# A change to a kernel

A Trainium2 kernel in Tile. Each change is traced through the code before it is run; then its result is given, and at the end why.

## The inputs

From the reference program:

~~~python
D_MODEL = 1024
BATCH = 1
SEQ = 1024
DEPTH = 2
GRID_W = 64
CTX_LEN = 256
N_MIXERS = 2
RET_HEADS = 4
RET_QK_DIM = D_MODEL // RET_HEADS
RET_V_DIM = 2 * D_MODEL // RET_HEADS
RET_CHUNK = 128
DECAY_EXP_FWD = 5.0
DECAY_EXP_BWD = 5.5
ROPE_BASE = 10000.0
CONV_WIDTH = 3
FFN_HIDDEN = -(-8 * D_MODEL // (3 * 256)) * 256
N_RET_LAYERS = (DEPTH + N_MIXERS - 1) // N_MIXERS
N_CONV_LAYERS = DEPTH // N_MIXERS
EPS = 1e-6
kernel_name = "hybrid_retention_shortconv_dit"
_drawn_inputs = setup_inputs
def setup_inputs(seed: int = 0) -> dict:
    key = jax.random.key(seed)
    ks = jax.random.split(key, 20)
    D, F = D_MODEL, FFN_HIDDEN
    nrm = jax.random.normal
    f32 = jnp.float32
    return {
        "x": nrm(ks[0], (BATCH, SEQ, D), f32),
        "c": nrm(ks[1], (BATCH, D), f32),
        "ctx": nrm(ks[2], (BATCH, CTX_LEN, D), f32),
        "c_ctx": nrm(ks[3], (D,), f32),
        "ada_w": nrm(ks[4], (DEPTH, D, 6 * D), f32) * (0.5 * D ** -0.5),
        "ada_b": nrm(ks[5], (DEPTH, 6 * D), f32) * 0.02,
        "norm_mix": 1.0 + 0.02 * nrm(ks[6], (DEPTH, D), f32),
        "norm_ffn": 1.0 + 0.02 * nrm(ks[7], (DEPTH, D), f32),
        "ret_w_qkvg": nrm(ks[8], (N_RET_LAYERS, D, 6 * D), f32) * D ** -0.5,
        "ret_w_o": nrm(ks[9], (N_RET_LAYERS, 2 * D, D), f32) * (2 * D) ** -0.5,
        "conv_w_in": nrm(ks[10], (N_CONV_LAYERS, D, 3 * D), f32) * D ** -0.5,
        "conv_w": nrm(ks[11], (N_CONV_LAYERS, CONV_WIDTH, D), f32) * CONV_WIDTH ** -0.5,
        "conv_w_out": nrm(ks[12], (N_CONV_LAYERS, D, D), f32) * D ** -0.5,
        "ffn_w1": nrm(ks[13], (DEPTH, D, F), f32) * D ** -0.5,
        "ffn_w3": nrm(ks[14], (DEPTH, D, F), f32) * D ** -0.5,
        "ffn_w2": nrm(ks[15], (DEPTH, F, D), f32) * F ** -0.5,
        "final_norm": 1.0 + 0.02 * nrm(ks[16], (D,), f32),
    }
def setup_inputs(seed=0):
    import zlib
    import numpy as np
    out = dict(_drawn_inputs(seed))
    spreads = {}
    factors = {'norm_mix': 3.885, 'norm_ffn': 6.457, 'final_norm': 2.85}
    for name, (base, spread) in spreads.items():
        noise = np.random.default_rng([zlib.crc32(name.encode()), seed]).standard_normal(out[name].shape)
        drawn = base * np.exp(spread * noise) if base else spread * noise
        out[name] = __import__('jax').numpy.asarray(drawn.astype(out[name].dtype))
    for name, factor in factors.items():
        out[name] = (out[name] * factor).astype(out[name].dtype)
    return out
~~~

## The kernel

This version passes the check below. Parts that the changes do not touch are left out, as marked.

~~~python
from collections import deque
from contextlib import ExitStack
import numpy as np
import concourse.bass as bass
import concourse.tile as tile
from concourse import mybir
from concourse._compat import with_exitstack
from concourse.masks import make_identity
F32 = mybir.dt.float32
F32R = mybir.dt.float32r
I32 = mybir.dt.int32
AF = mybir.ActivationFunctionType
ALU = mybir.AluOpType
P = 128
D = 1024
T = 1024
CTX = 256
TB = 512
NTB = T // TB
KT = D // P
HEADS = 4
DK = 256
DV = 512
NCH = T // P
NCX = CTX // P
FH = 2816
FT = FH // P
EPS = 1e-6
OT = HEADS * DV // P
ADA = ((0, 2), (0, 4), (0, 3), (0, 5), (1, 1), (1, 0), (1, 2), (1, 4), (1, 3), (1, 5))
C_ADAB = 0
C_NMIX = 96
C_NFFN = 112
C_FIN = 128
C_CONV = 136
N_COLS = 160
N_UNITS = 38
N_EXTRA = 6
N_TILES = 12
W_AHEAD = 8
G_AHEAD = 3
ADA_EARLY = 42
@with_exitstack
def hybrid_kernel(ctx: ExitStack, tc: tile.TileContext, a: dict):
    nc = tc.nc
    const = ctx.enter_context(tc.tile_pool(name="const", bufs=1))
    up = ctx.enter_context(tc.tile_pool(name="up", bufs=N_UNITS))
    tp = ctx.enter_context(tc.tile_pool(name="tp", bufs=N_TILES))
    sm = ctx.enter_context(tc.tile_pool(name="sm", bufs=4))
    dr = ctx.enter_context(tc.tile_pool(name="dr", bufs=1, space=bass.MemoryType.DRAM))
    pp = ctx.enter_context(
        tc.tile_pool(name="pp", bufs=8, space=bass.MemoryType.PSUM, reuse_waits="tile")
    )
    def unit():
        return up.tile([P, 2, 512], F32R, tag="u", name="u")
    def raw():
        return up.tile([P, 1024], F32, tag="u", name="raw")
    def ttile():
        return tp.tile([P, 512], F32, tag="t", name="tt")
    first_phase = ExitStack()
    extra = {"e": first_phase.enter_context(tc.tile_pool(name="ep", bufs=N_EXTRA))}
    def raw2():
        return extra["e"].tile([P, 1024], F32, tag="e", name="raw2")
    def next_phase():
        first_phase.close()
        extra["l"] = ctx.enter_context(tc.tile_pool(name="lp", bufs=2 * N_EXTRA))
    def ttile2():
        return extra["l"].tile([P, 512], F32, tag="l", name="t2")
    def bank():
        return pp.tile([P, 512], F32, tag="p", name="ps")
    cols = const.tile([P, N_COLS], F32, name="cols")
    nc.sync.dma_start(cols, a["cols"])
    cc = const.tile([P, KT, 2], F32, name="cc")
    nc.sync.dma_start(cc, a["cc"])
    sc = const.tile([P, KT, 2], F32, name="sc")
    nc.scalar.activation(sc, cc, AF.Silu)
    ident = const.tile([P, P], F32, name="ident")
    make_identity(nc, ident)
    ones = const.tile([P, P], F32, name="ones")
    nc.vector.memset(ones, 1.0)
    hooks = deque()
    def nothing():
        pass
    def unit_done(n=1):
        for _ in range(n):
            if hooks:
                work = hooks.popleft()
                work()
                if work is nothing:
                    return
    def flush():
        while hooks:
            hooks.popleft()()
    def split(dst_hi, dst_lo, src, eng=None):
        nc.scalar.copy(dst_hi, src)
        (eng or nc.vector).tensor_sub(dst_lo, src, dst_hi.bitcast(F32))
    def mm3(ps, w_hi, w_lo, x_hi, x_lo, first, last, group=True):
        kw = {} if group else {"skip_group_check": True}
        nc.tensor.matmul(ps, w_hi, x_lo, start=first, stop=False, **kw)
        nc.tensor.matmul(ps, w_lo, x_hi, start=False, stop=False, **kw)
        nc.tensor.matmul(ps, w_hi, x_hi, start=False, stop=last, **kw)
    def rsqrt(dst, v, n):
        s = sm.tile([P, 8], I32, tag="rs_i", name="rs_i")
# ... lines 104 to 109 left out
        for _ in range(3):
            u = sm.tile([P, 8], F32, tag="rs_u", name="rs_u")
# ... lines 112 to 118 left out
    def to_scale(s, gain):
        nc.vector.scalar_tensor_tensor(s, s, 1.0, gain, op0=ALU.add, op1=ALU.mult)
    def ada_raw(b):
        out = []
        for half in range(2):
            r = raw()
            nc.sync.dma_start(r, a["ada_w"][b, :, half * 1024 : (half + 1) * 1024])
            out += [r[:, k * 256 : (k + 1) * 256] for k in range(4)]
        return out
    mods = {k: const.tile([P, KT], F32, name=f"ada_{k[0]}_{k[1]}") for k in ADA}
    gains = {(0, 4): C_NFFN, (1, 1): C_NMIX + 8, (1, 4): C_NFFN + 8}
    c_row = const.tile([P, D], F32, name="c_row")
    ada_w, ada_sums = {}, {}
    def ada_load(t):
        if t < ADA_EARLY:
            r = raw()
            ada_w[t] = [r[:, :512], r[:, 512:]]
            nc.sync.dma_start(r, a["ada_t"][t])
        elif t < len(ADA) * KT:
            ada_w[t] = [ttile2(), ttile2()]
            for e in range(2):
                nc.sync.dma_start(ada_w[t][e], a["ada_t"][t][:, e * 512 : (e + 1) * 512])
    def ada_start():
        nc.sync.dma_start(c_row, a["c_row"].to_broadcast([P, D]))
        nc.scalar.activation(c_row, c_row, AF.Silu)
        ada_load(0)
        ada_load(1)
    def ada_next():
# ... lines 147 to 153 left out
        if ct == 0:
            ada_sums[i, n] = sm.tile([P, 2, KT], F32, tag="ada", name="ada")
# ... lines 156 to 169 left out
    def until(ready):
        while not ready():
            hooks.popleft()()
    def urgent(work):
        hooks.extendleft(reversed(work))
    def ada_both(i, chunk, mid=nothing):
# ... lines 176 to 194 left out
        out = const.tile([P, KT, 2], F32, name=f"adab_{i}_{chunk}")
# ... lines 196 to 200 left out
        return out
    def sq_add(acc, h, first, n=512, eng=nc.vector):
        if first:
            nc.scalar.activation(acc[:, :n], h, AF.Square)
        else:
            s = ttile()
            nc.scalar.activation(s[:, :n], h, AF.Square)
            eng.tensor_tensor(acc[:, :n], acc[:, :n], s[:, :n], op=ALU.add)
    def rstd(acc, nb, ps):
        for j in range(nb):
            nc.tensor.matmul(
                ps[:, j : j + 1], acc[:, j * P : (j + 1) * P], ones[:, 0:1],
                start=True, stop=True,
            )
        v = sm.tile([P, 8], F32, tag="rs_v", name="rs_v")
        nc.vector.tensor_scalar(
            v[:, :nb], ps[:, :nb], 1.0 / D, EPS, op0=ALU.mult, op1=ALU.add
        )
        y = sm.tile([P, 8], F32, tag="rs_y", name="rs_y")
        rsqrt(y[:, :nb], v[:, :nb], nb)
        return y
    def rstd_diag(acc, n):
        nb = n // P
        y = rstd(acc, nb, bank())
        dg = ttile()
        for j in range(nb):
            nc.vector.tensor_scalar(
                dg[:, j * P : (j + 1) * P], ident, y[:, j : j + 1], None, op0=ALU.mult
            )
        return dg
    def spread(dg, n):
        rb = bank()
        nc.tensor.matmul(rb[:, :n], ones, dg[:, :n], start=True, stop=True)
        return rb
    def modulated(dst_hi, dst_lo, h, s, sh, rb, n, eng=None):
        nc.vector.scalar_tensor_tensor(
            h, h, s, rb[:, :n], op0=ALU.mult, op1=ALU.mult
        )
        if eng is None:
            nc.scalar.activation(dst_hi, h, AF.Identity, bias=sh)
            nc.vector.scalar_tensor_tensor(
                dst_lo, h, sh, dst_hi.bitcast(F32), op0=ALU.add, op1=ALU.subtract
            )
        else:
            nc.scalar.activation(h, h, AF.Identity, bias=sh)
            split(dst_hi, dst_lo, h, eng)
    def load_raw(src, nk, alloc=raw):
        out = []
        for j in range(2):
            r = alloc()
            nc.sync.dma_start(r[:, : nk * P], src[:, j * nk * P : (j + 1) * nk * P])
            out.append(r)
        return out
# ... lines 254 to 256 left out
        def part(j, kt, n):
            if room[1] == 4:
                room[:] = unit(), 0
            u, used = room
            s = slice(used * P, (used + n) * P)
            split(u[:, 0, s], u[:, 1, s], raws[j][:, kt * P : (kt + n) * P])
            for k in range(n):
                c = slice((used + k) * P, (used + k + 1) * P)
                out[kt + k, j] = (u[:, 0, c], u[:, 1, c])
            room[1] += n
# ... lines 267 to 277 left out
    def load_pair(src, nk):
        out = {}
        for step in pair_steps(out, src, nk):
            step()
        return out
    def grouped(steps, n):
        def run(i):
            for step in steps[i : i + n]:
                step()
        return [lambda i=i: run(i) for i in range(0, len(steps), n)]
    def product(xs, w, nk, tb, j):
        ps = bank()
        for kt in range(nk):
            x = xs[kt, tb]
            mm3(ps, *w[kt, j], x[:, 0], x[:, 1], kt == 0, kt == nk - 1)
        return ps
    def linear(xs, nk, blocks, order, pops):
        ws = {}
        def weights(n):
            if n < len(blocks) and n not in ws:
                src = blocks[n][0]
                ws[n] = src if isinstance(src, dict) else load_pair(src, nk)
        weights(0)
        for tb in order:
# ... lines 302 to 308 left out
    def in_parts(src):
        u = unit()
        split(u[:, 0], u[:, 1], src)
        return u
    S_X = {1: (0, 0), 2: (1, 0), 3: (1, 1)}
    S_ALL = range(1, 8)
    S_AHEAD = 4
    def x_parts(xc, n, kt, t):
        u = unit()
        split(u[:, 0], u[:, 1], t)
        xc[n][kt] = u
    def x_sums(xc, b, kt):
        x11, x12, x21, x22 = (b[kt + 4 * i, j] for i in range(2) for j in range(2))
        def step(n, dst, p, q):
            nc.vector.tensor_sub(dst, p, q)
            x_parts(xc, n, kt, dst)
        def seven():
            nc.vector.tensor_sub(x21, x21, x12)
            step(7, x12, x12, x11)
# ... lines 328 to 332 left out
        }
    def winograd(xc, blocks, tail, alloc=raw, order=(0, 1), also=nothing):
        seq = [(0, 2), (0, 1)]
        for p in range(len(blocks)):
# ... lines 337 to 339 left out
        def load(p, j):
            if p < len(blocks):
                r = alloc()
                nc.sync.dma_start(r, blocks[p][0][:, j * 1024 : (j + 1) * 1024])
                raws[p] = [*raws.get(p, ()), r[:, :512], r[:, 512:]]
# ... lines 345 to 365 left out
        def loads():
            load(0, 0)
            load(0, 1)
        ahead = [loads] + [lambda i=i: weight(i) for i in range(S_AHEAD)]
        return ahead, lambda: winograd_products(xc, blocks, tail, seq, ws, weight, order, also)
    def winograd_products(xc, blocks, tail, seq, ws, weight, order, also):
        banks, m = {}, {}
        for i, (p, n) in enumerate(seq):
# ... lines 374 to 409 left out
    def spilled(name, *counts, shape=(P, 512)):
        if not counts:
            return dr.tile(list(shape), F32, name=name)
        return [spilled(f"{name}_{i}", *counts[1:], shape=shape) for i in range(counts[0])]
# ... lines 414 to 422 left out
    def piece(src):
        out = []
        for e in range(2):
            r = raw2()
            nc.sync.dma_start(r, src[:, e * 1024 : (e + 1) * 1024])
            out += [r[:, :512], r[:, 512:]]
        return out
# ... lines 430 to 433 left out
    acc = ttile()
    for kt, h in enumerate(ch):
# ... lines 436 to 442 left out
    def ctx_load(n):
        if n < 2 * len(ctx_blocks):
            c_raws[n] = piece(ctx_blocks[n // 2][n % 2])
    def ctx_weight(b, kt):
        if b < len(ctx_blocks):
            c_ws[b, kt] = in_parts(c_raws[2 * b + kt // 4][kt % 4])
    def middle():
        rb = spread(box["dg"], CTX)
        for kt, h in enumerate(ch):
            nc.vector.scalar_tensor_tensor(
                h, h, s1[:, kt, 1:2], rb[:, :CTX], op0=ALU.mult, op1=ALU.mult
            )
        ctx_load(0)
        ctx_load(1)
        for kt in range(4):
            ctx_weight(0, kt)
    sh1 = ada_both(0, 0, middle)
    ac = {}
    for kt, h in enumerate(ch):
# ... lines 462 to 472 left out
    def load_x(tb):
        for kt in range(KT):
            nc.sync.dma_start(xt[kt, tb], a["xT"][kt, tb])
    def x_hooks(tb):
        box = {}
        def sq(k2):
            if k2 == 0:
                box["acc"] = ttile()
            for kt in (2 * k2, 2 * k2 + 1):
                sq_add(box["acc"], xt[kt, tb], kt == 0, TB, nc.gpsimd)
        def diag():
            box["dg"] = rstd_diag(box["acc"], TB)
        def mod(k2):
            if k2 == 0:
                box["rb"] = spread(box["dg"], TB)
            for kt in (2 * k2, 2 * k2 + 1):
                h = xt[kt, tb]
                nc.vector.scalar_tensor_tensor(
                    h, h, s1[:, kt, 0:1], box["rb"], op0=ALU.mult, op1=ALU.mult
                )
                nc.scalar.activation(h, h, AF.Identity, bias=sh1[:, kt, 0:1])
# ... lines 494 to 498 left out
    def x_operand(n, kt):
        if n in S_X:
            i, j = S_X[n]
            x_parts(xc, n, kt, xt[kt + 4 * i, j])
            return
        if kt not in x_made:
            x_made[kt] = x_sums(xc, xt, kt)
        x_made[kt][n]()
    def operand_hooks(n):
        return [lambda kt=kt: x_operand(n, kt) for kt in range(4)]
    kdec = const.tile([P, HEADS, NCH + NCX, 2], F32, name="kdec")
    nc.scalar.dma_start(kdec, a["kdec"])
    odec = const.tile([P, HEADS, 2], F32, name="odec")
# ... lines 512 to 518 left out
    ss = [sm.tile([P, NCH], F32, name=f"ss{h}", bufs=1) for h in range(HEADS)]
    ys = [sm.tile([P, NCH], F32, name=f"ys{h}", bufs=1) for h in range(HEADS)]
    def chunk(n, d):
        return NCH + n if n < NCX else (n - NCX if d == 0 else NCH + NCX - 1 - n)
    def get(key, src):
        if key not in loaded:
            t = ttile2() if key[0] in roomy else ttile()
            nc.sync.dma_start(t, src)
            loaded[key] = t
    def load_update(h, n, d):
        c = chunk(n, d)
        get(("k", h, c // 2, d), k_d[h][c // 2])
        get(("v", h, c), v_d[h][c])
    def load_read(h, n, d):
        c = chunk(n, d)
        for m in range(2):
            get(("q", h, c // 4, m), q_d[h][m][c // 4])
        if d == 0:
            get(("s", h, c // 4), s_d[h][c // 4])
            get(("v", h, c), v_d[h][c])
    def value(h, c):
        if (h, c) not in vs:
            v = loaded["v", h, c]
            t = unit()
            nc.scalar.copy(t[:, 0], v)
            nc.gpsimd.tensor_sub(t[:, 1], v, t[:, 0].bitcast(F32))
            vs[h, c] = t
    def prepare_update(h, n, d):
        c = chunk(n, d)
        k = loaded["k", h, c // 2, d][:, (c % 2) * DK : (c % 2 + 1) * DK]
        kd = kdec[:, h, c, d : d + 1]
        pool, tag = (up, "u") if h == 0 and n <= NCX else (tp, "t")
        t = pool.tile([P, 2, DK], F32R, tag=tag, name="kh")
        nc.scalar.activation(t[:, 0], k, AF.Copy, scale=kd)
        nc.vector.scalar_tensor_tensor(
            t[:, 1], k, kd, t[:, 0].bitcast(F32), op0=ALU.mult, op1=ALU.subtract
        )
        kh[h, n, d] = t
        value(h, c)
    def prepare_read(h, n, d):
        if d == 0:
            value(h, chunk(n, d))
    def prepare_queries(h, n, d):
        c = chunk(n, d)
        if (h, c // 4) not in qh:
            qh[h, c // 4] = []
            for m in range(2):
                t = unit()
                split(t[:, 0], t[:, 1], loaded["q", h, c // 4, m])
                qh[h, c // 4].append(t)
        if d == 0 and (h, c // 4) not in sh:
            t = unit()
            split(t[:, 0], t[:, 1], loaded["s", h, c // 4])
            sh[h, c // 4] = t
    def update(h, n, d):
        c = chunk(n, d)
        if n == 0:
            st[d] = [bank(), bank()]
        v, k = vs[h, c], kh[h, n, d]
        for m in range(2):
            mm3(
                st[d][m], k[:, 0, m * P : (m + 1) * P], k[:, 1, m * P : (m + 1) * P],
                v[:, 0], v[:, 1], n == 0, True, n == 0,
            )
        if n >= NCX - 1:
            f = float(np.exp((n - NCX + 1) * P * lg[h][d]))
            s_hl[d] = []
            for m in range(2):
                s = unit()
                nc.scalar.activation(s[:, 0], st[d][m], AF.Copy, scale=f)
                nc.vector.scalar_tensor_tensor(
                    s[:, 1], st[d][m], f, s[:, 0].bitcast(F32),
                    op0=ALU.mult, op1=ALU.subtract,
                )
                s_hl[d].append(s)
# ... lines 594 to 596 left out
        t0 = slice((c % 4) * P, (c % 4 + 1) * P)
# ... lines 598 to 615 left out
        nc.scalar.activation(sq, o, AF.Square, accum_out=ss[h][:, c : c + 1])
    def rms(h):
        vv = sm.tile([P, 8], F32, tag="rs_v", name="rs_v")
        nc.vector.tensor_scalar(vv, ss[h], 1.0 / DV, EPS, op0=ALU.mult, op1=ALU.add)
        rsqrt(ys[h], vv, NCH)
    def gate(h, c):
        if c < NCH:
            gt = ttile()
            nc.sync.dma_start(gt, g_d[h][c])
            gates[h, c] = gt
# ... lines 626 to 639 left out
    def o_finish():
        while o_late:
            o_late.pop()()
# ... lines 643 to 651 left out
        def part(*k):
            return o_parts[p, *k, c4 // 2]
        def store(dst, src):
            if c4 % 2:
                nc.gpsimd.dma_start(dst[:, c4 - 1 : c4 + 1].rearrange("p c x -> p (c x)"), src)
# ... lines 657 to 681 left out
    def ahead(i, on_read, on_update, d):
        if i < len(seq):
            if seq[i][0] is not None:
                on_read(*seq[i][0], d)
            for u in seq[i][1]:
                on_update(*u, d)
    roomy = ["v", "k"]
    def start():
        for i in range(3):
            for d in range(2):
                ahead(i, load_read, load_update, d)
        for d in range(2):
            ahead(0, prepare_read, prepare_update, d)
        roomy.remove("k")
    def no_update(h, n, d):
        pass
    def ctx_out(b, t, ps):
        out = ttile()
        nc.scalar.copy(out, ps)
        if b >= 2:
            nc.scalar.dma_start(v_d[b - 2][NCH + t], out)
            return
        for e in range(2):
            nc.scalar.dma_start(
                k_d[2 * b + e][NCH // 2][:, t * DK : (t + 1) * DK], out[:, e * DK : (e + 1) * DK]
            )
# ... lines 708 to 711 left out
        for kt in range(4, KT):
# ... lines 713 to 729 left out
    T_ORDER = (2, 1, 5, 6, 7, 4, 3)
    T_PIECE = {2: ("12",), 1: ("11",), 5: ("21", "22")}
# ... lines 732 to 734 left out
        def load_piece(p, name):
            raws[p, name] = piece(blocks[p][0][int(name[0]) - 1, int(name[1]) - 1])
        def load(i):
            if i < len(seq):
                p, n = seq[i]
                for name in T_PIECE.get(n, ()):
                    load_piece(p, name)
            if 2 <= i < len(seq) + 2 and seq[i - 2][1] == 6:
                load_piece(seq[i - 2][0], "12")
# ... lines 744 to 760 left out
        def loads():
            load(0)
            load(1)
        ahead = [loads] + [lambda kt=kt: weight(0, kt) for kt in range(4)]
        return ahead, lambda at={}: by_tokens_products(blocks, seq, ws, load, weight, at)
    def by_tokens_products(blocks, seq, ws, load, weight, at):
        banks, m = {}, {}
        for i, (p, n) in enumerate(seq):
            if i in at:
                at[i]()
            load(i + 2)
            until(lambda: len(xc[n]) == 4 and len(ws) >= 4)
            consume = blocks[p][1]
            w = [ws.pop((i, kt)) for kt in range(4)]
            for t in range(4):
                weight(i + 1, t)
                first = n in (1, 2, 5)
                where = {2: "b", 5: "c", 3: "c"}.get(n, "a"), t
                if first:
                    banks[where] = bank()
                ps = banks[where]
                for kt in range(4):
                    x = xc[n][kt][:, :, t * P : (t + 1) * P]
                    mm3(
                        ps, x[:, 0], x[:, 1], w[kt][:, 0], w[kt][:, 1],
                        first and kt == 0, kt == 3, False,
                    )
                if n in (2, 6, 7):
                    m[n, t] = ttile()
                    nc.scalar.copy(m[n, t], ps)
                if n in (1, 3):
                    r = m.pop((2 if n == 1 else 6, t))
                    nc.vector.tensor_add(r, r, ps)
                    consume(0, t if n == 1 else 4 + t, r, True)
                if n == 7:
                    r = m.pop((7, t))
                    nc.vector.tensor_add(r, r, banks["c", t])
                    consume(1, 4 + t, r, True)
                if n == 4:
                    consume(1, t, ps, False)
                unit_done()
                if t % 2:
                    blocks[p][2]()
    def turned(h, c0, k2):
        ps = bank()
        for e in range(2):
            for m in range(2):
                o = e * DK + m * P
                nc.tensor.transpose(ps[:, o : o + P], k2[m][:, e * P : (e + 1) * P], ident)
        t = ttile()
        nc.scalar.copy(t, ps)
        nc.scalar.dma_start(k_d[h][c0 // 2], t)
    def scores(h, tb, qs, ks):
        ps = bank()
        for c in range(4):
            o = c * P
# ... lines 817 to 822 left out
        nc.vector.tensor_tensor(
            t.rearrange("p (c i) -> p c i", c=4), ps.rearrange("p (c i) -> p c i", c=4),
            mask[:, h].unsqueeze(1).to_broadcast([P, 4, P]), op=ALU.mult,
        )
        nc.scalar.dma_start(s_d[h][tb], t)
    rope = {}
    def load_rope():
        rope["t"] = [raw(), raw()]
        for e in range(2):
            nc.scalar.dma_start(rope["t"][e], a["rope"][:, e])
        mask_t = ttile()
        nc.scalar.dma_start(mask_t, a["mask"])
        rope["mask"] = mask_t.rearrange("p (h i) -> p h i", h=HEADS)
    def rotary(alloc, done):
        early = {}
        def consume(j, tb, ps, own):
            if tb not in early:
                early[tb] = ps
                return
            cos, sin = (r[:, tb * TB : (tb + 1) * TB] for r in rope["t"])
            x = early.pop(tb)
            first, other = (sin, cos) if j == 0 else (cos, sin)
            r, c = alloc(), ttile()
            out = [r[:, :TB], r[:, TB:]]
            nc.gpsimd.tensor_tensor(out[0], x, first, op=ALU.mult)
            nc.gpsimd.tensor_tensor(x, x, other, op=ALU.mult)
            nc.vector.tensor_tensor(c, ps, sin if j else cos, op=ALU.mult)
            nc.vector.tensor_tensor(out[1], ps, cos if j else sin, op=ALU.mult)
            def sums():
                if j:
                    nc.vector.tensor_sub(out[0], out[0], c)
                else:
                    nc.vector.tensor_sub(out[0], c, out[0])
                nc.vector.tensor_add(out[1], out[1], x)
                done(tb, out)
            urgent([nothing, sums])
# ... lines 859 to 861 left out
        def queries(tb, out):
            qs[tb] = out
            for m in range(2):
                nc.scalar.dma_start(q_d[h][m][tb], out[m])
        def keys(tb, ks):
            def both():
                for e in range(2):
                    turned(h, tb * 4 + e * 2, [k[:, e * 2 * P : (e + 1) * 2 * P] for k in ks])
            hooks.extend([lambda: scores(h, tb, qs[tb], ks), both])
# ... lines 871 to 874 left out
    def valued(p):
        def consume(j, c, ps, own):
            t = ps
            if not own:
                t = ttile()
                nc.scalar.copy(t, ps)
            nc.scalar.dma_start(v_d[2 * p + j][c], t)
        return consume
    def gated(p):
        def consume(j, c, ps, own):
            t = ps if own else ttile()
            nc.scalar.activation(t, ps, AF.Silu)
            nc.scalar.dma_start(g_d[2 * p + j][c], t)
        return consume
# ... lines 889 to 901 left out
    g_ahead, g_products = by_tokens([(a["w_g"][p], gated(p), ada_next) for p in range(2)])
    last = 2 * len(T_ORDER) - 1
    def close():
        next_phase()
        start()
    ctx_layer(v_ahead)
    hooks.append(ada_start)
    v_products({last - 1: load_rope, last: lambda: urgent(qk_ahead)})
    mask = rope["mask"]
    qk_products()
    rope.clear()
    g_products({last: close})
    H = {}
    D_OUT = {1: (0, 0), 5: (1, 1), 6: (0, 1), 3: (0, 1), 7: (1, 1), 2: (0, 0), 4: (1, 0)}
    D_AHEAD = 3
    D_LOADS = 3
    D_FIRST = (1, 5, 6)
    def down(src, nh, w, gate, residual, order, consume, then=(), last=False):
        seq = [(n, i) for n in (1, 5, 6, 3, 7, 4, 2) for i in range(nh)]
        wr, ws, xl, xs, accs = {}, {}, {}, {}, {}
        def w_load(k, half):
            if k not in wr:
                wr[k] = raw()
            c = slice(half * 512, (half + 1) * 512)
            nc.sync.dma_start(wr[k][:, c], w[k][:, c])
        def w_add(i):
            nc.gpsimd.dma_start(wr[i][:, 512:], w[nh + i][:, 512:], accum_op=ALU.add)
        loaded = [0]
        def x_loads(end, must=False):
            while loaded[0] < min(end, len(seq)):
                m = loaded[0]
                if src(*seq[m]) is None:
                    if not must:
                        return
                    until(lambda: src(*seq[m]) is not None)
                xl[m] = ttile()
                dst, x = xl[m], src(*seq[m])
                if len(x.shape) == 3:
                    dst = dst.rearrange("p (c t) -> p c t", c=4)
                nc.sync.dma_start(dst, x)
                loaded[0] += 1
        def operands(m):
            x_loads(m + 1, True)
            x_loads(m + 1 + D_LOADS)
            if m >= len(seq):
                return
            n, i = seq[m]
            xs[m] = in_parts(xl.pop(m))
            wa, wc = wr[i][:, :512], wr[i][:, 512:]
            if n != 1:
                wb, wd = wr[nh + i][:, :512], wr[nh + i][:, 512:]
            if n == 6:
                nc.vector.tensor_sub(wc, wc, wa)
            if n in (3, 7):
                t = ttile()
                nc.vector.tensor_sub(t, wb if n == 3 else wd, wc)
            else:
                t = wa if n == 1 else {5: wc, 6: wc, 2: wb, 4: wd}[n]
            ws[m] = in_parts(t)
        def load_h():
            for kt in range(4, KT):
                H[kt, order[0]] = ttile2()
                nc.sync.dma_start(H[kt, order[0]], residual(kt, order[0]))
        def update(n, kt, tb, ps):
            g = gate[:, kt : kt + 1]
            if n in D_FIRST:
                h = H[kt, tb] = ttile() if n == 1 else ttile2()
                nc.scalar.activation(h, ps, AF.Copy, scale=g)
                nc.gpsimd.dma_start(h, residual(kt, tb), accum_op=ALU.add)
            else:
                h = H[kt, tb]
                nc.vector.scalar_tensor_tensor(h, ps, g, h, op0=ALU.mult, op1=ALU.add)
        def norm_steps(tb):
            box = {}
            def diag():
                box["dg"] = rstd_diag(accs[tb], TB)
            def bank_of(i, step):
                if i == 0:
                    box["rb"] = spread(box["dg"], TB)
                step(box["rb"])
            return [diag, nothing] + [lambda i=i, f=f: bank_of(i, f) for i, f in enumerate(consume(tb))]
        def complete(kt, tb):
            h = H[kt, tb]
            new = tb not in accs
            if new:
                accs[tb] = ttile()
            sq_add(accs[tb], h, new)
            if not last:
                nc.scalar.dma_start(h_d[kt][tb], h)
        ahead = [lambda i=i: w_load(i, 0) for i in range(nh)]
        ahead[3:3] = [lambda: x_loads(D_LOADS)]
        ahead += [lambda m=m: operands(m) for m in range(D_AHEAD)]
        def step(ps, c, w, x, first, end):
            k = slice(c * P, (c + 1) * P)
            mm3(ps, w[:, 0, k], w[:, 1, k], x[:, 0], x[:, 1], first, end, False)
        def run():
            banks, kept = {}, []
            def finished(n, c, ps):
                j, r = D_OUT[n]
                kt, tb = 4 * j + c, order[r]
                update(n, kt, tb, ps)
                if n in (3, 7, 2, 4):
                    complete(kt, tb)
            for m, (n, i) in enumerate(seq):
                which = "A" if n in (1, 6, 7, 4) else "B"
                if i == 0:
                    if n == 7:
                        load_h()
                    if n == 5:
                        until(lambda: src(2, nh - 1) is not None)
                    if n in (1, 5, 2):
                        banks[which] = [bank() for _ in range(4)]
                    if n == 4:
                        hooks.extend(then[:1])
                        hooks.extend(norm_steps(order[1]))
                        hooks.extend(then[1:])
                    if n == 2 and last:
                        hooks.extend(
                            f for kt in range(4, KT)
                            for f in (lambda kt=kt: result_tile(kt), lambda kt=kt: result_turn(kt))
                        )
                if n == 1:
                    w_load(i, 1)
                    w_load(nh + i, 1)
                    w_add(i)
                if n == 6:
                    w_load(nh + i, 0)
                until(lambda: m in ws)
                operands(m + D_AHEAD)
                w, x = ws.pop(m), xs.pop(m)
                held = last and n == 2
                if held:
                    kept.append((w, x))
                for c in range(3 if held else 4):
                    step(banks[which][c], c, w, x, n in (1, 5, 2) and i == 0, i == nh - 1)
                if i == nh - 1:
                    for c in range(3 if held else 4):
                        finished(n, c, banks[which][c])
                unit_done(2 if n in (1, 2, 4) or nh == 4 else 1)
            if last:
                flush()
                for kt in range(3):
                    result_tile(kt)
                for i, (w, x) in enumerate(kept):
                    step(banks["B"][3], 3, w, x, i == 0, i == nh - 1)
                    if i >= nh - 6 and i % 2:
                        result_turn((i - nh + 6) // 2, range(3))
                finished(2, 3, banks["B"][3])
                result_tile(3)
                result_turn(3, range(3))
                result_end(accs[order[0]])
            else:
                hooks.extend(norm_steps(order[0]))
        return ahead, run
    def h_of(kt, tb):
        return h_d[kt][tb]
    def x_steps(n_pairs):
        parts, have = {}, set()
        def put(n, pr, t):
            (nc.scalar if n < 4 else nc.gpsimd).dma_start(x_d[n - 1][pr], t)
            have.add((n, pr))
        def take(pr, i, j, t):
            parts[pr, i, j] = t
            if (i, j) != (0, 1):
                put({(0, 0): 1, (1, 0): 2, (1, 1): 3}[i, j], pr, t)
            if all((pr, i, j) in parts for i in range(2) for j in range(2)):
                x11, x12, x21, x22 = (parts.pop((pr, i, j)) for i in range(2) for j in range(2))
                t2, t4 = [], []
                def one():
                    nc.vector.tensor_sub(x12, x12, x11)
                    put(5, pr, x12)
                    t2.append(ttile2())
                    nc.vector.tensor_sub(t2[0], x22, x12)
                    put(6, pr, t2[0])
                def two():
                    nc.vector.tensor_sub(x11, t2[0], x11)
                    put(7, pr, x11)
                    t4.append(ttile2())
                    nc.vector.tensor_sub(t4[0], x21, t2[0])
                    put(4, pr, t4[0])
                hooks.extend([nothing] * (4 if pr == 0 else 0) + [one, two])
        return take, lambda n, pr: x_d[n - 1][pr] if (n, pr) in have else None
    def modulator(xs, s, sh):
        def one(kt, tb, rb):
            x = unit()
            modulated(
                x[:, 0], x[:, 1], H[kt, tb], s[:, kt : kt + 1], sh[:, kt : kt + 1], rb, TB,
                nc.vector,
            )
            xs[kt, tb] = x
        return lambda tb: [lambda rb, kt=kt: one(kt, tb, rb) for kt in range(KT)]
    def up_layer(xs, w_plain, blocks, n_plain, tail, order, also=nothing):
        tiles = {(kt, r): H[kt, tb] for kt in range(KT) for r, tb in enumerate(order)}
        xc = {n: {} for n in S_ALL}
        sums = [x_sums(xc, tiles, kt) for kt in range(4)]
        ahead, products = winograd(
            xc, blocks[n_plain:], (7, lambda: hooks.extend(tail)), raw, order, also
        )
        hooks.extend(ahead[:3])
# ... lines 1101 to 1103 left out
        plain = [(w_plain, blocks[0][1])] + blocks[1:n_plain]
        linear(xs, KT, plain, order, 4)
        for n, (i, j) in S_X.items():
            xc[n].update({kt: xs[kt + 4 * i, order[j]] for kt in range(4)})
        products()
        flush()
    def ffn(i, xs, w_plain, consume, order, then=(), last=False):
        sv = {}
        take, src = x_steps(FT // 2)
        def pair(pr):
            def act(j, tb, ps, own):
                t = ps if own else ttile()
                nc.scalar.activation(t, ps, AF.Silu)
                sv[pr, j, tb] = t
            def mul(j, tb, ps, own):
                t = sv.pop((pr, j, tb))
                nc.vector.tensor_tensor(t, t, ps, op=ALU.mult)
                take(pr, j, order.index(tb), t)
            return [(a["w1"][i, pr], act), (a["w3"][i, pr], mul)]
        count = iter(range(10**6))
        def also():
            n = next(count)
            if i == 0 and n == 12:
                ada_load(ADA_EARLY)
                ada_load(ADA_EARLY + 1)
            elif n > 12 and n % 3 == 0:
                ada_next()
        ahead, run = down(
            src, FT // 2, a["w2"][i], mods[i, 5], h_of, order, consume, then, last
        )
        blocks = [x for pr in range(FT // 2) for x in pair(pr)]
        up_layer(xs, w_plain, blocks, 2, grouped(ahead, 3), order, also)
        run()
    def result(tb):
        def one(kt, rb):
            t = ttile()
            nc.vector.scalar_tensor_tensor(
                t, H[kt, tb], cols[:, C_FIN + kt : C_FIN + kt + 1], rb,
                op0=ALU.mult, op1=ALU.mult,
            )
            nc.sync.dma_start(a["outT"][kt * P : (kt + 1) * P], t)
        return [lambda rb, kt=kt: one(kt, rb) for kt in range(KT)]
    r_tiles, r_banks = {}, {}
    half = KT // 2
    def result_turn(kt, tts=range(4)):
        for tt in tts:
            k = tt, kt // half
            if k not in r_banks:
                r_banks[k] = bank()
            o = kt % half * P
            nc.tensor.transpose(
                r_banks[k][:, o : o + P], r_tiles[kt][:, tt * P : (tt + 1) * P], ident
            )
    def result_tile(kt):
        r_tiles[kt] = ttile()
        nc.scalar.activation(
            r_tiles[kt], H[kt, 1], AF.Copy, scale=cols[:, C_FIN + kt : C_FIN + kt + 1]
        )
    def result_end(acc):
        ps = r_banks[3, 0] = bank()
        y = rstd(acc, 4, ps)
        for kt in range(4):
            result_turn(kt, (3,))
        for e in (1, 0):
            for tt in range(4):
                r = ttile()
                ps = r_banks[tt, e]
                if tt % 2:
                    nc.scalar.activation(r, ps, AF.Copy, scale=y[:, tt : tt + 1])
                else:
                    nc.vector.tensor_scalar(r, ps, y[:, tt : tt + 1], None, op0=ALU.mult)
                nc.sync.dma_start(a["out"][tt * P : (tt + 1) * P, e * 512 : (e + 1) * 512], r)
    o_ready = set()
    def o_src(n, i):
        p, b = i // 4, i % 4
        k, tb = S_X.get(n, (0 if n == 5 else 1, 0))
        if 2 * p + k not in o_ready:
            return None
        src = og_d[2 * p + k][tb] if n in S_X else os_d[{5: 0, 6: 1, 7: 2, 4: 3}[n]][p]
        return src[:, :, b * P : (b + 1) * P]
    fx, w_plain = {}, {}
    o_ahead, o_run = down(
        o_src, OT // 2, a["w_o"], mods[0, 2], lambda kt, tb: a["xT"][kt, tb], (0, 1),
        modulator(fx, mods[0, 4], mods[0, 3]),
        grouped(pair_steps(w_plain, a["w1"][0, 0], KT), 2),
    )
    for i, (r, _) in enumerate(seq):
        for d in range(2):
            ahead(i, read, update, d)
            ahead(i + 1, prepare_read, prepare_update, d)
            ahead(i + 2, prepare_queries, no_update, d)
            ahead(i + 3, load_read, load_update, d)
            unit_done(2 if i > 2 * NCH else 1)
            if i == len(seq) - W_AHEAD and d == 0:
                hooks.extend(grouped(o_ahead, 4))
        if r is not None and r[1] == steps - 1:
            h = r[0]
            rms(h)
# ... lines 1202 to 1212 left out
    def conv_tap(k, ft):
        o = C_CONV + k * 8 + ft
        return cols[:, o : o + 1]
    cx = {}
    def conv_blocks(pr):
        def gates_c(j, tb, ps, own):
            t = ps
            if not own:
                t = ttile()
                nc.scalar.copy(t, ps)
            cx[pr, j, tb] = t
        def gated_x(j, tb, ps, own):
            t = cx[pr, j, tb]
            nc.vector.tensor_tensor(t, t, ps, op=ALU.mult)
        held = []
        def conv(j, tb, ps, own):
            if (j, tb) == (0, 0):
                held.append(ps)
                return
            if held:
                conv_one(0, 0, held.pop())
            conv_one(j, tb, ps)
        def conv_one(j, tb, ps):
            ft = pr + 4 * j
            y = ttile()
            x, other = cx[pr, j, tb], cx[pr, j, 1 - tb]
            nc.scalar.activation(y, x, AF.Copy, scale=conv_tap(1, ft))
            pieces = [(0, y[:, 1:], x[:, : TB - 1]), (2, y[:, : TB - 1], x[:, 1:])]
            if tb == 0:
                pieces.append((2, y[:, TB - 1 :], other[:, :1]))
            else:
                pieces.append((0, y[:, :1], other[:, TB - 1 :]))
            for k, dst, src in pieces:
                nc.vector.scalar_tensor_tensor(
                    dst, src, conv_tap(k, ft), dst, op0=ALU.mult, op1=ALU.add
                )
            nc.vector.tensor_tensor(y, y, ps, op=ALU.mult)
            take(pr, j, tb, y)
        return [
# ... lines 1252 to 1265 left out
def _constants():
# ... lines 1267 to 1269 left out
    ang = np.concatenate(
        [pos.astype(np.float32)[None] * freqs[:, None] for pos in (tok // 64, tok % 64)]
    ).astype(np.float64)
    rope = np.stack([np.cos(ang), np.sin(ang)], axis=1)
    h = np.arange(HEADS)
    lf = np.log1p(-np.exp2(-5.0 - h)).astype(np.float32).astype(np.float64)
    lb = np.log1p(-np.exp2(-5.5 - h)).astype(np.float32).astype(np.float64)
    scale = DK**-0.5
    p = np.arange(P)
    kdec = np.zeros((P, HEADS, NCH + NCX, 2), np.float64)
    for c in range(NCH):
        i = (c * P + p)[:, None]
        kdec[:, :, c, 0] = np.exp(-(i + 1) * lf) * scale
        kdec[:, :, c, 1] = np.exp((i - T) * lb) * scale
    for c in range(NCX):
        i = (c * P + p)[:, None]
        kdec[:, :, NCH + c, 0] = np.exp((CTX - 1 - i) * lf) * scale
        kdec[:, :, NCH + c, 1] = np.exp(i * lb) * scale
    odec = np.stack([np.exp((p[:, None] + 1) * lf), np.exp((P - p[:, None]) * lb)], axis=2)
    j, i = p[:, None, None], p[None, None, :]
    both = np.where(j < i, 1.0, np.where(j == i, 2.0, np.exp((j - i) * (lf + lb)[None, :, None])))
    mask = both * np.exp(-(j + 1) * lf[None, :, None]) * scale
    return {
        "rope": rope.astype(np.float32),
# ... lines 1294 to 1297 left out
def _blocks(w, nk):
    return w.reshape(nk, P, -1, 2, P).transpose(2, 1, 3, 0, 4).reshape(-1, P, nk * 256)
def _col(v):
    return v.reshape(-1, KT, P).transpose(2, 0, 1).reshape(P, -1)
def _layout(i):
# ... lines 1303 to 1306 left out
    def pieces(x):
        x = x.reshape(2, 4, P, -1, 2, 512).transpose(3, 4, 0, 2, 1, 5)
        return x.reshape(-1, 2, 2, P, 2048)
    def rows(w):
        return w.reshape(-1, P, w.shape[-1])
    def paired(w):
        x = w.reshape(D, 2, -1, P).transpose(0, 2, 1, 3).reshape(D, -1)
        return _blocks(x, KT)
    heads = i["ret_w_o"][0].reshape(HEADS, DV, D)
    arrays = {
        "xT": i["x"][0].reshape(NTB, TB, KT, P).transpose(2, 0, 3, 1),
        "cxT": i["ctx"][0].reshape(CTX, KT // 2, 2, P).transpose(1, 3, 2, 0)
        .reshape(KT // 2, P, 2 * CTX),
        "cc": np.stack([_col(i["c"][0]), _col(i["c_ctx"])], axis=2),
        "cols": np.concatenate(
            [_col(i["ada_b"]), _col(i["norm_mix"]), _col(i["norm_ffn"]), _col(i["final_norm"]),
             _col(i["conv_w"][0])], axis=1,
# ... lines 1324 to 1343 left out
def kernel(**inputs):
# ... lines 1345 to 1349 left out
    for name, v in given.items():
        arrays[f"in_{name}"] = v
        aps[name] = nc.dram_tensor(
            f"in_{name}", v.shape, mybir.dt.from_np(v.dtype), kind="ExternalInput"
        ).ap()
    aps["outT"] = nc.dram_tensor("out_T", (D, TB), F32, kind="ExternalOutput").ap()
    aps["out"] = nc.dram_tensor("out", (T - TB, D), F32, kind="ExternalOutput").ap()
# ... lines 1357 to 1362 left out
~~~

## The check

Each version is built for the chip and then run in the instruction-level simulator with its race detector on. The run must end, and the outputs must be finite and agree with the reference within bounds. A version can fail by a data race, a semaphore race, a deadlock, NaN or inf, wrong values, a read of memory that it has not written, or a refusal by the build. The simulator fills memory that was never written with NaN and refuses most reads of bytes that still belong to an earlier tile. Tile gives a tile its slot at its first write; tiles of one tag take their slots in the order in which the code first writes them, while other ready work may be reordered; a deadlock over slots is found when the kernel is built. The race detector takes semaphore waits and drains, with what follows from them, as order. Queue order serves between TensorE's matmuls and transposes, except in the row-tile case below; on another engine it does not order a compute instruction's write after an earlier compute instruction's read, whatever the distance. It also counts as data races, when nothing orders them, two engines on one PSUM bank and 32-partition quadrant, reads included; two matmuls from different row tiles of one tiling mode into one bank and quadrant; and two Pool instructions in which different Q7 cores both read or both write the same 16 partitions, the cores being counted from each operand's start partition. A wait on an engine's compute instruction covers its earlier compute instructions. Most reads of SBUF or PSUM bytes last written under another tensor's name are refused, padding included.

## Change 1, to the kernel above

~~~diff
--- before.py
+++ after.py
@@ -914,6 +914,8 @@
     H = {}
     D_OUT = {1: (0, 0), 5: (1, 1), 6: (0, 1), 3: (0, 1), 7: (1, 1), 2: (0, 0), 4: (1, 0)}
     D_AHEAD = 3
+    TOKENS = slice(0, TB)
+    LATER = slice(0, TB // 2), slice(TB // 2, TB)
     D_LOADS = 3
     D_FIRST = (1, 5, 6)
     def down(src, nh, w, gate, residual, order, consume, then=(), last=False):
@@ -962,14 +964,14 @@
             for kt in range(4, KT):
                 H[kt, order[0]] = ttile2()
                 nc.sync.dma_start(H[kt, order[0]], residual(kt, order[0]))
-        def update(n, kt, tb, ps):
+        def update(n, kt, tb, ps, t):
             g = gate[:, kt : kt + 1]
             if n in D_FIRST:
                 h = H[kt, tb] = ttile() if n == 1 else ttile2()
                 nc.scalar.activation(h, ps, AF.Copy, scale=g)
                 nc.gpsimd.dma_start(h, residual(kt, tb), accum_op=ALU.add)
             else:
-                h = H[kt, tb]
+                h, ps = H[kt, tb][:, t], ps[:, t]
                 nc.vector.scalar_tensor_tensor(h, ps, g, h, op0=ALU.mult, op1=ALU.add)
         def norm_steps(tb):
             box = {}
@@ -980,28 +982,31 @@
                     box["rb"] = spread(box["dg"], TB)
                 step(box["rb"])
             return [diag, nothing] + [lambda i=i, f=f: bank_of(i, f) for i, f in enumerate(consume(tb))]
-        def complete(kt, tb):
+        def complete(kt, tb, t):
             h = H[kt, tb]
-            new = tb not in accs
-            if new:
+            if tb not in accs:
                 accs[tb] = ttile()
-            sq_add(accs[tb], h, new)
+                nc.scalar.activation(accs[tb], h, AF.Square)
+            else:
+                sq_add(accs[tb][:, t], h[:, t], False, t.stop - t.start)
             if not last:
                 nc.scalar.dma_start(h_d[kt][tb], h)
         ahead = [lambda i=i: w_load(i, 0) for i in range(nh)]
         ahead[3:3] = [lambda: x_loads(D_LOADS)]
         ahead += [lambda m=m: operands(m) for m in range(D_AHEAD)]
-        def step(ps, c, w, x, first, end):
+        def step(ps, c, w, x, t, first, end):
             k = slice(c * P, (c + 1) * P)
-            mm3(ps, w[:, 0, k], w[:, 1, k], x[:, 0], x[:, 1], first, end, False)
+            mm3(ps[:, t], w[:, 0, k], w[:, 1, k], x[:, 0, t], x[:, 1, t], first, end, False)
         def run():
             banks, kept = {}, []
-            def finished(n, c, ps):
+            def finished(n, c, ps, t):
                 j, r = D_OUT[n]
                 kt, tb = 4 * j + c, order[r]
-                update(n, kt, tb, ps)
+                update(n, kt, tb, ps, t)
                 if n in (3, 7, 2, 4):
-                    complete(kt, tb)
+                    complete(kt, tb, t)
+                if last and n in (2, 4):
+                    result_tile(kt, t)
             for m, (n, i) in enumerate(seq):
                 which = "A" if n in (1, 6, 7, 4) else "B"
                 if i == 0:
@@ -1017,8 +1022,7 @@
                         hooks.extend(then[1:])
                     if n == 2 and last:
                         hooks.extend(
-                            f for kt in range(4, KT)
-                            for f in (lambda kt=kt: result_tile(kt), lambda kt=kt: result_turn(kt))
+                            lambda kt=kt: result_turn(kt, LATER[0]) for kt in range(4, KT)
                         )
                 if n == 1:
                     w_load(i, 1)
@@ -1029,27 +1033,38 @@
                 until(lambda: m in ws)
                 operands(m + D_AHEAD)
                 w, x = ws.pop(m), xs.pop(m)
-                held = last and n == 2
-                if held:
+                t = TOKENS
+                if last and n == 2:
                     kept.append((w, x))
-                for c in range(3 if held else 4):
-                    step(banks[which][c], c, w, x, n in (1, 5, 2) and i == 0, i == nh - 1)
+                    t = LATER[0]
+                for c in range(4):
+                    step(banks[which][c], c, w, x, t, n in (1, 5, 2) and i == 0, i == nh - 1)
                 if i == nh - 1:
-                    for c in range(3 if held else 4):
-                        finished(n, c, banks[which][c])
+                    for c in range(4):
+                        finished(n, c, banks[which][c], t)
                 unit_done(2 if n in (1, 2, 4) or nh == 4 else 1)
             if last:
                 flush()
-                for kt in range(3):
-                    result_tile(kt)
-                for i, (w, x) in enumerate(kept):
-                    step(banks["B"][3], 3, w, x, i == 0, i == nh - 1)
-                    if i >= nh - 6 and i % 2:
-                        result_turn((i - nh + 6) // 2, range(3))
-                finished(2, 3, banks["B"][3])
-                result_tile(3)
-                result_turn(3, range(3))
-                result_end(accs[order[0]])
+                acc = accs[order[0]]
+                for c in range(4):
+                    ps = bank()
+                    for i, (w, x) in enumerate(kept):
+                        step(ps, c, w, x, LATER[1], i == 0, i == nh - 1)
+                    finished(2, c, ps, LATER[1])
+                    if c == 0:
+                        for kt in range(4):
+                            result_turn(kt, LATER[0])
+                        y = result_norm(acc, LATER[0])
+                    if c == 1:
+                        result_end(y, LATER[0])
+                        for kt in range(4, KT):
+                            result_turn(kt, LATER[1])
+                    if c > 1:
+                        result_turn(c - 2, LATER[1])
+                y = result_norm(acc, LATER[1])
+                for c in (2, 3):
+                    result_turn(c, LATER[1])
+                result_end(y, LATER[1])
             else:
                 hooks.extend(norm_steps(order[0]))
         return ahead, run
@@ -1143,35 +1158,32 @@
             )
             nc.sync.dma_start(a["outT"][kt * P : (kt + 1) * P], t)
         return [lambda rb, kt=kt: one(kt, rb) for kt in range(KT)]
-    r_tiles, r_banks = {}, {}
+    r_banks = {}
     half = KT // 2
-    def result_turn(kt, tts=range(4)):
-        for tt in tts:
+    def result_turn(kt, t):
+        for tt in range(t.start // P, t.stop // P):
             k = tt, kt // half
             if k not in r_banks:
                 r_banks[k] = bank()
             o = kt % half * P
             nc.tensor.transpose(
-                r_banks[k][:, o : o + P], r_tiles[kt][:, tt * P : (tt + 1) * P], ident
+                r_banks[k][:, o : o + P], H[kt, 1][:, tt * P : (tt + 1) * P], ident
             )
-    def result_tile(kt):
-        r_tiles[kt] = ttile()
-        nc.scalar.activation(
-            r_tiles[kt], H[kt, 1], AF.Copy, scale=cols[:, C_FIN + kt : C_FIN + kt + 1]
-        )
-    def result_end(acc):
-        ps = r_banks[3, 0] = bank()
-        y = rstd(acc, 4, ps)
-        for kt in range(4):
-            result_turn(kt, (3,))
+    def result_tile(kt, t):
+        h = H[kt, 1][:, t]
+        nc.scalar.activation(h, h, AF.Copy, scale=cols[:, C_FIN + kt : C_FIN + kt + 1])
+    def result_norm(acc, t):
+        return rstd(acc[:, t], (t.stop - t.start) // P, bank())
+    def result_end(y, t):
+        t0 = t.start // P
         for e in (1, 0):
-            for tt in range(4):
+            for tt in range(t0, t.stop // P):
                 r = ttile()
-                ps = r_banks[tt, e]
+                ps, f = r_banks.pop((tt, e)), y[:, tt - t0 : tt - t0 + 1]
                 if tt % 2:
-                    nc.scalar.activation(r, ps, AF.Copy, scale=y[:, tt : tt + 1])
+                    nc.scalar.activation(r, ps, AF.Copy, scale=f)
                 else:
-                    nc.vector.tensor_scalar(r, ps, y[:, tt : tt + 1], None, op0=ALU.mult)
+                    nc.vector.tensor_scalar(r, ps, f, None, op0=ALU.mult)
                 nc.sync.dma_start(a["out"][tt * P : (tt + 1) * P, e * 512 : (e + 1) * 512], r)
     o_ready = set()
     def o_src(n, i):
~~~

### Trace

1. The diff, in order.
 - `TOKENS` and `LATER` are new slices: 0:512, and 0:256 with 256:512.
 - `update` takes `t` and slices `H` and `ps` outside `D_FIRST`.
 - `complete` squares the whole tile into `accs[tb]` the first time and afterwards adds columns `t` (tag "t").
 - `step` slices output and moving operand by `t`. `finished` also calls `result_tile` for n in (2, 4) in the last layer.
 - The n == 2 hooks become four `result_turn(kt, LATER[0])`.
 - The main loop runs n == 2 over four banks and the first 256 tokens. The tail redoes four products for the other 256 in fresh banks (tag "p").
 - `r_tiles` disappears, `result_tile` scales `H` in place, `result_norm` is new, and `result_end` pops banks.

2. Calls with `t = TOKENS`. For every n in a non-last layer, `H[kt, tb][:, 0:512]` and `ps[:, 0:512]` are the former whole operands. `sq_add(accs[tb][:, t], h[:, t], False, 512)` gives the old call. The first call writes `accs[tb]` over all 512 columns, as before. Non-last layers therefore keep their arithmetic, and the `h_d` store still follows `update`.

3. Can a partial call be the first to touch `accs[order[0]]`, leaving columns unset? The sequence is 1, 5, 6, 3, 7, 4, 2, and `D_OUT` sends 4 to (1, 0) and 2 to (0, 0). n = 4 reaches `complete` for `order[0]` first, with `TOKENS`, so kt = 4 writes all 512 columns and kt = 5..7 add to all of them. n = 2 then adds 0:256 four times in the loop and 256:512 four times in the tail. Each column receives eight squares.

4. In-place scaling. `result_tile` overwrites `H[kt, 1][:, t]`. Which `order` holds in the last layer? `result` writes `outT`, the first 512 tokens, through `norm_steps(order[1])`, while the old tail paired `H[kt, 1]` with `accs[order[0]]`; that gives order[0] = 1. Inside `finished` the sequence is `update`, `complete`, `result_tile`, so the square reads unscaled values, and Tile orders the overwrite after that read. Is any piece scaled twice? kt = 4..7 is scaled once over 512 columns at n = 4. kt = 0..3 is scaled on 0:256 in the loop and on 256:512 in the tail. Each element meets its gain once.

5. Other readers of the scaled tiles. The hooks of `result(tb)` use tb = order[1] = 0, a different set of `H` tiles, and `norm_steps(order[0])` is queued only in the `else` branch. Only `result_turn` reads the scaled columns of `H[kt, 1]` afterwards, and it wants scaled data.

6. Products, n = 2, nh = 11. Loop: i = 0 has `start` on `banks["B"][c][:, 0:256]`; i = 5 accumulates; i = 10 stops, and `finished(2, c, ..., LATER[0])` reads `ps[:, 0:256]` only. Tail: for each c a new `bank()` gets `start` at i = 0 on columns 256:512, ten further accumulations, and a read of 256:512 only. The unwritten halves are never read. The Trainium skill's PSUM page says a `first_mm` matmul clears written-bits over the whole 2 KiB bank. Could that harm another open group? Each bank holds one group at a time, the halves lie in different tiles, and transposes go to their own `r_banks`; nothing shares a bank. `x[:, 0, t]` is 256 columns of a `[P, 2, 512]` unit, paired with 256 output columns.

7. `kept` holds 11 pairs, so 22 of 38 "u" slots, the same number as before. All eleven are read in every one of the four tail passes, and nothing new asks for units in the tail.

8. PSUM slots, eight in tag "p". At the start of n = 2, the A banks are being emptied by `update` and four B banks open. The hooks add (0,1) and (1,1), making six. A `spread` bank left from `norm_steps` would make seven. The tail at c = 0 adds ps0, seven with B still held; the four B reads are already traced and depend on nothing later, so (0,0), (1,0) and the norm bank fit as B is released. At c = 1 the open ones are four `r_banks`, the norm bank, ps0 until its update, and ps1: seven. `result_end` then empties four, and (2,1), (3,1) follow. c = 2 adds ps2, (2,0), (3,0); c = 3 adds ps3, then one norm bank. At most (2,1), (3,1), (2,0), (3,0), ps2, ps3 and the norm bank are open together, again seven. No bank waits on a reader that is traced after its own first write, so no cycle forms.

9. Is every popped bank complete? `result_end(y, LATER[0])` at c = 1 pops tt 0, 1 for e = 1, 0. Keys (0,1), (1,1) got kt 4..7 from hooks, at the latest at `flush()`; (0,0), (1,0) got kt 0..3 at c = 0. Each is four 128-column transposes, 512 columns. The second call pops tt 2, 3: e = 1 filled at c = 1; e = 0 by kt 0 at c = 2, kt 1 at c = 3, kt 2 and 3 after the loop. `result_turn(0, LATER[1])` at c = 2 follows `finished(2, 0, ps, LATER[1])` at c = 0, so its source is updated and scaled.

10. `result_norm(acc, LATER[0])` at c = 0 comes after all four loop additions to 0:256, giving `y[:, 0:2]`; `tt - t0` is 0, 1. For `LATER[1]`, t0 = 2 and the indices are again 0, 1. The call follows c = 3. `rstd` writes columns 0:2 of its bank and `tensor_scalar` reads `ps[:, :2]`. The two "rs_y" tiles fit its four slots.

11. Tag "t", twelve slots. `H[0..3, 1]` come from `ttile()` at n = 1, `accs` adds one, and the eight former `r_tiles` are gone. Squares and `r` tiles rotate through about seven slots, freed by VectorE adds and output DMAs. Demand is below the old one.

12. Ordering and legality. Writes to `H` columns 256:512 overlap no transposed bytes of 0:256; where the same bytes are touched, VectorE, ScalarE and TensorE are ordered by Tile's dependencies. Transposes take fp32 `H` tiles with the fp32 `ident`. Scalar and Vector read PSUM one tensor at a time and write SBUF. `result_tile` and `result_norm` are bound before the last `run` executes. `conv_blocks`, `up_layer` and neighbouring lines are partly left out; nothing rests on them.

13. Weighing up: no fault was found. The riskiest access is the in-place scaling of `H[kt, 1]` before it is transposed. It is closed by the order in `finished`, with `complete(kt, tb, t)` ahead of `result_tile(kt, t)`, and by slices that meet each column once. The forecast is that the version passes.

Verdict before the run: it passes the check (chance of passing: 88 in 100).

### Result

The version passed the check. It also gave the right result on a Trainium2 chip.

## Why change 1 passed

A near version deadlocked:

~~~text
DeadlockException: Deadlock detected!
Tile tt_21888 (needed by I-21889, InstActivation from kernel.py::207) is waiting for a slot of tag 't' of pool 'tp' (bufs=12); all of that tag's slots are held by tt_20343, tt_20346, tt_20349, tt_20352, tt_21643, tt_21645, tt_21651, tt_21657, tt_21663, tt_21873, tt_21879, tt_21885.
If the tiles on a line above must be live at the same time, raise bufs= for their tag or give some of them another tag.
  line 1373, in kernel: with tile.TileContext(nc) as tc:
~~~

From that version to this one:

~~~diff
--- before.py
+++ after.py
@@ -1159,5 +1159,5 @@
             nc.sync.dma_start(a["outT"][kt * P : (kt + 1) * P], t)
         return [lambda rb, kt=kt: one(kt, rb) for kt in range(KT)]
-    r_tiles, r_banks = {}, {}
+    r_banks = {}
     half = KT // 2
     def result_turn(kt, t):
@@ -1168,13 +1168,9 @@
             o = kt % half * P
             nc.tensor.transpose(
-                r_banks[k][:, o : o + P], r_tiles[kt][:, tt * P : (tt + 1) * P], ident
+                r_banks[k][:, o : o + P], H[kt, 1][:, tt * P : (tt + 1) * P], ident
             )
     def result_tile(kt, t):
-        if kt not in r_tiles:
-            r_tiles[kt] = ttile()
-        nc.scalar.activation(
-            r_tiles[kt][:, t], H[kt, 1][:, t], AF.Copy,
-            scale=cols[:, C_FIN + kt : C_FIN + kt + 1],
-        )
+        h = H[kt, 1][:, t]
+        nc.scalar.activation(h, h, AF.Copy, scale=cols[:, C_FIN + kt : C_FIN + kt + 1])
     def result_norm(acc, t):
         return rstd(acc[:, t], (t.stop - t.start) // P, bank())
~~~

The tight place is tag "t", with twelve slots. At the last trip of n = 2, `H[0..3, 1]` must stay live because the tail still updates columns 256:512, and `accs[order[0]]` stays live too. That is five tiles.

The line that keeps it right is `nc.scalar.activation(h, h, AF.Copy, ...)` on `H[kt, 1][:, t]`: scaling takes no new tile, so seven slots remain for squares and results.

The near version ran `r_tiles[kt] = ttile()` at the first call for each `kt` and kept each tile for `result_turn(kt, LATER[1])` in the tail. Four such tiles come from n = 4 and three from c = 0..2 of n = 2: 4 + 1 + 4 + 3 = 12.

The message lists twelve holders that group the same way. Likely tt_20343 to tt_20352 are `H`, tt_21643 the sum, tt_21645 to tt_21663 and tt_21873 to tt_21885 scaled tiles. Likely tt_21888 is the c = 3 square in `sq_add`, needed by I-21889.

Every holder is released only by tail work, which the code writes later. The rule comes from the stated check: same-tag tiles are first written in code order. The older kernel scaled whole tiles, so each `H` tile was finished with once copied.

The trace in hindsight. The forecast was right. Step 11 decides it: twelve slots, four `H` tiles and one sum, about seven left, with `r_tiles` gone. It compares only with the old demand and does not count the 12 tiles that the near version holds. Step 4 closes the other risk of the same edit, since `complete` squares `H` before `result_tile` overwrites it and each column is scaled once.



The recount agrees: 22 units kept, eight squares per column, at most seven banks in the tail. The result settles the open slot questions in the build and the ordering questions in the simulator, and the separate chip run gave the right values. No step rested on left-out lines; step 12 names some and relies on none.

To carry over. When a change splits a pass into halves so that source tiles stay live into a later tail, count the source tiles, the sums and any copies held in the same tag at the last trip, plus the next scratch tile, against `bufs`. Where a copy is made in place, check that every other reader of the unscaled values comes first.
